# State-space and attention token mixer followed by grouped top-two mixture of experts

A Trainium2 kernel in raw Bass, and a series of changes to it. Each change is traced through the code, then its result is given.

The kernel normalises 512 tokens, projects them, and runs a state-space scan over 16 state tiles and chunked attention, whose gated outputs are merged in `mg` and projected by `w_out` onto the residual `xr`. A router then picks two experts per token, and Pool scatters their records into `lists` and loads them back as `lst`. The expert phase handles 32 experts in a software pipeline: Pool gathers token rows into `xe`, the Tensor engine turns and multiplies them, the Scalar and Vector engines evacuate PSUM into `oe`, and Pool scatters `oe` into `yrow`. Records sit in four `rc` slots, and `xe` and `oe` have two halves each. Explicit semaphores that count experts order their reuse; if an expert has more than 128 tokens, `overflow` runs further rounds.

## The inputs

The reference program's inputs, by name, type and shape:

~~~text
x: float32 [1, 512, 1024]
g_mix: float32 [1, 1024]
w_in: float32 [1, 1024, 3328]
q_norm: float32 [1, 64]
k_norm: float32 [1, 64]
ssm_lambda_re: float32 [1, 32, 64]
ssm_lambda_im: float32 [1, 32, 64]
ssm_log_step: float32 [1, 32]
ssm_b_re: float32 [1, 32, 64, 16]
ssm_b_im: float32 [1, 32, 64, 16]
ssm_c_re: float32 [1, 32, 16, 64]
ssm_c_im: float32 [1, 32, 16, 64]
ssm_d: float32 [1, 32, 16]
ssm_w_glu: float32 [1, 512, 512]
ssm_b_glu: float32 [1, 512]
attn_sinks: float32 [1, 8]
w_ssm_proj: float32 [1, 512, 1024]
w_attn_proj: float32 [1, 512, 1024]
w_out: float32 [1, 1024, 1024]
g_ffn: float32 [1, 1024]
w_group_router: float32 [1, 1024, 4]
b_group_router: float32 [1, 4]
w_expert_router: float32 [1, 4, 1024, 8]
b_expert_router: float32 [1, 4, 8]
w_expert_gate: float32 [1, 4, 8, 1024, 256]
w_expert_up: float32 [1, 4, 8, 1024, 256]
w_expert_down: float32 [1, 4, 8, 256, 1024]
~~~

## The kernel

This version passes the check below. Parts that the changes do not touch are left out, as marked.

~~~python
from contextlib import ExitStack
import numpy as np
import concourse.bass as bass
from concourse import mybir
F32 = mybir.dt.float32
I32 = mybir.dt.int32
ALU = mybir.AluOpType
ACT = mybir.ActivationFunctionType
AX = mybir.AxisListType
P = 128
D = 1024
KD = D // P
T = 512
TT = T // P
CH = 512
NG, SG, NS = 32, 16, 64
ST = NG * NS // P
NH, HD = 8, 64
NKV = 2
PAIRS = NH // 2
QKV = NH * HD + 2 * NKV * HD
CHUNK = 64
NC = T // CHUNK
W_IN = CH + QKV + 2 * D
COLS = 256
BLOCK = KD * COLS
RING = 4
NGRP, EPG = 4, 8
NE = NGRP * EPG
DE = 256
SLOTS = 4
NR = NGRP + NE
EPS = 1e-6
MAGIC = 12582912.0
TWO_PI = 6.283185
NONE = 4096
LN2_HI, LN2_LO = 0.693359375, -2.12194440e-4
C_ID, C_TRI, C_ONE = 0, 128, 256
C_T = 384
C_ROPE = C_T + T
C_GL = C_ROPE + TT * 32
C_I4 = C_GL + 4
C_I8 = C_I4 + NGRP
C_E = C_I8 + EPG
C_REC = C_E + NE
C_Q = C_REC + TT * 8
C_N = C_Q + 1
# ... lines 48 to 71 left out
class Order:
    def __init__(self, eng, sem):
        self.eng, self.sem, self.n = eng, sem, 0
    def mark(self, ins):
        self.n += 1
        ins.then_inc(self.sem, 1)
        return self.n
    def wait(self, n=None):
        self.eng.wait_ge(self.sem, self.n if n is None else n)
    def link(self, ins):
        self.mark(ins)
        self.wait()
class Banks:
    def __init__(self):
        self.used = [0] * 8
        self.of = {}
        self.turn = 0
    def take(self, key, bank=None):
        if bank is None:
            bank = 5 + self.turn % 3
            self.turn += 1
        self.of[key] = (bank, self.used[bank])
        self.used[bank] += 1
def slot_work(t):
    if t < 4:
        return [("qkv", 3 * t + i) for i in range(3)]
    return [("gate", t - 4)]
# ... lines 99 to 143 left out
def weight_blocks():
    blocks = [("in", c) for c in range(W_IN // COLS)]
    blocks += [("glu", 0), ("ssm", 0), ("att", 0), ("ssm", 1), ("att", 1)]
    return blocks + [("out", c) for c in range(D // COLS)]
def last_use(kind, c):
    if kind == "in":
        return ("u", 2 * c + 1) if c < 2 else ("qkv", 4 * c - 5) if c < 5 else ("gate", 2 * c - 9)
    return ("o", TT - 1, 1) if kind == "out" else ("glu", 3) if kind == "glu" else (kind, 4 * c + 3)
def build(nc, x, g_mix, w_in, q_norm, k_norm, lam_re, lam_im, log_step, b_re, b_im, c_re, c_im,
# ... lines 153 to 158 left out
    with ExitStack() as ctx:
        def sb(name, shape, dt=F32):
            return ctx.enter_context(nc.sbuf_tensor(name, [P, *shape], dt))
        def sem(name):
            return ctx.enter_context(nc.semaphore(name))
        pb = [ctx.enter_context(nc.psum_tensor(f"bank{i}", [P, 512], F32)) for i in range(8)]
# ... lines 165 to 170 left out
        gates = sb("gates", [2 * KD, T])
        slot0 = sb("slot0", [3 * BLOCK])
        slot1 = sb("slot1", [3 * BLOCK])
        slot2 = sb("slot2", [3 * BLOCK])
        qT = sb("qT", [PAIRS, T])
        kT = sb("kT", [NKV, CHUNK + T])
        v_mid = sb("v_mid", [NC // 2 - 1, NKV * HD])
        par = sb("par", [40, ST])
        g1 = sb("g1", [KD])
        g2 = sb("g2", [KD])
        dsk = sb("dsk", [4])
        bgl = sb("bgl", [4])
        qkn = sb("qkn", [2, HD])
        snk = sb("snk", [PAIRS])
        wr = sb("wr", [KD, NR])
        brt = sb("brt", [NR])
        small = sb("small", [64])
        soft = sb("soft", [2, 8, PAIRS])
        nrm = sb("nrm", [4, NH + NKV])
        bgh = sb("bgh", [4])
        none = sb("none", [512], I32)
        rc = sb("rc", [SLOTS, 4], I32)
        to = sb("to", [SLOTS], I32)
        idx = sb("idx", [TT, 2], I32)
        most = sb("most", [1], I32)
        ident = cst[:, C_ID:C_ID + P]
        tri = cst[:, C_TRI:C_TRI + P]
        ones = cst[:, C_ONE:C_ONE + P]
        tpos = cst[:, C_T:C_T + T]
        s5 = slot0[:, :].rearrange("p (n t) -> p n t", t=T)
        turn, rot = s5[:, 0], s5[:, 1]
        sin_t = [s5[:, 2], s5[:, 3]]
        cos_t = [s5[:, 4], s5[:, 5]]
        pr = [s5[:, 6 + n] for n in range(4)]
        st_re, st_im = s5[:, 10], s5[:, 11]
        raw_b = [slot0[:, 256 * n:256 * n + 256].rearrange("p (t h) -> p t h", h=SG) for n in range(2)]
        raw_c = [slot0[:, 512 + 256 * n:768 + 256 * n].rearrange("p (q s) -> p q s", s=NS) for n in range(2)]
        blk_b = [slot0[:, 1024 + 512 * n:1536 + 512 * n].rearrange("p (t g h) -> p t g h", g=2, h=SG)
                 for n in range(2)]
        blk_c = [slot0[:, 2048 + 512 * n:2560 + 512 * n].rearrange("p (q g s) -> p q g s", g=2, s=NS)
                 for n in range(2)]
        tmp_b = [slot0[:, 3072 + 256 * n:3328 + 256 * n].rearrange("p (t h) -> p t h", h=SG) for n in range(4)]
        qkv = slot1[:, 0:TT * QKV].rearrange("p (t c) -> p t c", c=QKV)
        kdup = slot1[:, 3072:4096].rearrange("p (t v r d) -> p t v r d", v=NKV, r=2, d=HD)
        prob = [slot1[:, 3072 + 512 * n:3584 + 512 * n].rearrange("p (h k) -> p h k", k=P) for n in range(2)]
        prT = [slot1[:, 4096 + 512 * n:4608 + 512 * n].rearrange("p (h k) -> p h k", k=P) for n in range(2)]
        sqk = slot1[:, 4096:4096 + 640]
        ropet = [slot1[:, 4736:4864], slot1[:, 4864:4928]]
        ropes = [slot1[:, 4928:5056], slot1[:, 5056:5120]]
        bw = slot1[:, 5120:6144].rearrange("p (q r s) -> p q r s", r=2, s=P)
        uT = slot2[:, 0:2048].rearrange("p (c t) -> p c t", t=T)
        yT = slot2[:, 2048:4096].rearrange("p (c t) -> p c t", t=T)
        y2 = slot2[:, 4096:6144].rearrange("p (c t) -> p c t", t=T)
        mg = gates
        sgl = xs[:, 0, :].rearrange("p (n t) -> p n t", t=T)
        mtmp = xs[:, 1, :].rearrange("p (n t) -> p n t", t=T)
        junk = qT[:, 0:2, :].rearrange("p a b -> p (a b)")
        quarter = cst[:, C_Q:C_Q + 1]
        rt = kT[:, :, :].rearrange("p a b -> p (a b)")
        lg = rt[:, 0:144].rearrange("p (t n) -> p t n", n=NR)
        goh = rt[:, 144:160].rearrange("p (t n) -> p t n", n=NGRP)
# ... lines 232 to 243 left out
        xeT = gf[:, 2048:4096].rearrange("p (n k c) -> p n k c", n=2, c=P)
        oe = gf[:, 4096:6144].rearrange("p (n d) -> p n d", d=D)
        hid = gf[:, 6144:6656].rearrange("p (n f) -> p n f", f=DE)
        sg = gf[:, 6656:7168].rearrange("p (n f) -> p n f", f=DE)
        hidT = gf[:, 7168:7680].rearrange("p (n j c) -> p n j c", n=2, c=P)
        lst = gf[:, 7680:8192].bitcast(I32).rearrange("p (i f) -> p i f", f=4)
        eslot = [slot0[:, :], slot1[:, :], slot2[:, :],
                 ring[:, 0:3, :].rearrange("p a b -> p (a b)")]
        hrow = nc.dram_tensor("normed_rows", (T, D), F32, kind="Internal").ap()
        lists = nc.dram_tensor("expert_lists", (T * NE, 4), I32, kind="Internal").ap()
        yrow = nc.dram_tensor("expert_rows", (2 * T, D), F32, kind="Internal").ap()
# ... lines 255 to 263 left out
        blk_done = sem("blk_done")
        turns, whole, rot_done, cs_done = sem("turns"), sem("whole_turns"), sem("rot_done"), sem("cs_done")
        prod_done, in_done = sem("rotated_products"), sem("rotated_inputs")
        out_prod, st_done, st_used = sem("state_products"), sem("states_done"), sem("states_used")
        sq_done, qk_done = sem("qk_squares"), sem("qk_normed")
        v_moved = sem("v_moved")
        y_act = sem("y_activated")
        m_done, p_exp, p_done = sem("max_done"), sem("probs_exp"), sem("probs_done")
        y2_done, mg_done = sem("glu_done"), sem("merged_done")
        ssq2_done, rstd2_done, xs2_done = sem("ssq2"), sem("rstd2"), sem("xs2_done")
        row_out = [sem(f"row{n}_stored") for n in range(2)]
        kt_zero, none_set, lists_set = sem("kt_zero"), sem("none_set"), sem("lists_set")
        dexp_in, dexp_out = sem("router_exp_in"), sem("router_exp_out")
        both_done, rec_done, most_done = sem("both_done"), sem("rec_done"), sem("most_done")
        listed, lst_in = sem("listed"), sem("lst_in")
        gu_in = [sem(f"gate_up{s}_loaded") for s in range(SLOTS)]
        dn_in = [sem(f"down{s}_loaded") for s in range(SLOTS)]
        rc_ready, to_ready, dma_begun = sem("record_ready"), sem("result_row_ready"), sem("indirect_dma_begun")
        xe_in = [sem(f"xe{n}_gathered") for n in range(2)]
        xt_full, xt_out = sem("xt_full"), sem("xt_out")
        gu_done, silu_done, hid_done = sem("gate_up_done"), sem("silu_done"), sem("hid_done")
        ht_full, ht_out, dn_done = sem("hidT_full"), sem("hidT_out"), sem("down_done")
        oe_act, oe_dve = sem("oe_act"), sem("oe_dve")
        sc_done = [sem(f"rows{n}_scattered") for n in range(2)]
        moe_done, y_in, out_ready, stored = sem("moe_done"), [sem(f"y_in{t}") for t in range(TT)], \
            sem("out_ready"), sem("stored")
        late = [(dsk[:, :], ssm_d.rearrange("(q g) h -> (g h) q", q=4)),
                (bgl[:, :], b_glu.rearrange("(q p) -> p q", p=P)),
                (g2[:, :], g_ffn.rearrange("(p k) -> p k", k=KD)),
                (qkn[:, 0, :], q_norm.unsqueeze(0).broadcast_to([P, HD])),
                (qkn[:, 1, :], k_norm.unsqueeze(0).broadcast_to([P, HD])),
                (snk[0:HD, :], sinks.rearrange("(a b) -> b a", b=2)[0:1, :].broadcast_to([HD, PAIRS])),
                (snk[HD:P, :], sinks.rearrange("(a b) -> b a", b=2)[1:2, :].broadcast_to([HD, PAIRS])),
# ... lines 297 to 303 left out
        def read_out(eng, key):
            b, n = of[key]
            eng.wait_ge(free[b], n + 1)
        def filled(eng, key):
            b, n = of[key]
            eng.wait_ge(full[b], n + 1)
            return pb[b]
        def states_read(eng, t):
            if t % 4 == 3:
                filled(eng, ("y", t // 4))
            else:
                eng.wait_ge(st_used, t + 1 - (t + 1) // 4)
        def wait(eng, s, value):
            if not isinstance(value, int) or value > 0:
                eng.wait_ge(s, value)
        def expert_steps(eng, step):
            for j in range(1, 5):
                step(j // 4, j % 4)
            with eng.Fori(0, 6) as r:
                for j in range(5, 9):
                    step(r + j // 4, j % 4)
            for j in range(29, 32):
                step(j // 4, j % 4)
        def overflow(eng, step):
            eng.wait_ge(most_done, 1)
            count = eng.value_load(most[0:1, 0:1], min_val=0, max_val=T)
            with eng.If(count > P):
                with eng.Fori(1, T // P) as q:
                    with eng.Fori(0, NE // 4) as r:
                        for u in range(4):
                            step(q * 8 + r, u, r * 4 + u)
        @block.sync
        def _(sp):
            for tt in range(TT):
                sp.dma_start(xr[:, tt, :], x[0, tt * P:(tt + 1) * P, :]).then_inc(x_in[tt], 16)
            w_rows = w_in.rearrange("(p k) n -> p k n", k=KD)
            o_rows = w_out.rearrange("(k p) n -> p k n", p=P)
            eg = w_eg.rearrange("g e (p k) f -> (g e) p (k f)", k=KD)
            eu = w_eu.rearrange("g e (p k) f -> (g e) p (k f)", k=KD)
            ed = w_ed.rearrange("g e (p j) d -> (g e) p (j d)", j=2)
            def weights(n, u, e):
                i = n * 4 + u
                wait(sp, gu_done, i - 3)
                sp.dma_start(eslot[u][:, 0:BLOCK], eg[e]).then_inc(gu_in[u], 16)
                sp.dma_start(eslot[u][:, BLOCK:2 * BLOCK], eu[e]).then_inc(gu_in[u], 16)
                wait(sp, dn_done, i - 3)
                sp.dma_start(eslot[u][:, 2 * BLOCK:], ed[e]).then_inc(dn_in[u], 16)
            for n, (kind, c) in enumerate(blocks):
                s = n % RING
                if n >= RING:
                    filled(sp, last_use(*blocks[n - RING]))
                if kind == "in":
                    src = w_rows[:, :, c * COLS:(c + 1) * COLS]
                elif kind == "out":
                    src = o_rows[:, :, c * COLS:(c + 1) * COLS]
                else:
                    w = {"glu": w_glu, "ssm": w_ssm, "att": w_att}[kind]
                    src = w.rearrange("(k p) n -> p k n", p=P)[:, :, c * 512:(c + 1) * 512]
                dst = ring[:, s, :].rearrange("p (k n) -> p k n", k=src.shape[1])
                sp.dma_start(dst, src).then_inc(ring_in[s], 16)
            sp.wait_ge(mg_done, KD)
            weights(0, 0, 0)
            weights(0, 1, 1)
            weights(0, 2, 2)
            filled(sp, ("o", TT - 1, 1))
            weights(0, 3, 3)
            with sp.Fori(1, NE // 4) as r:
                for u in range(4):
                    weights(r, u, r * 4 + u)
            overflow(sp, weights)
            sp.wait_ge(moe_done, 1)
            ys = [slot0[:, 2048 * t:2048 * (t + 1)] for t in range(3)] + [slot1[:, 0:2048]]
            for tt in range(TT):
                sp.dma_start(ys[tt].rearrange("p (c d) -> p c d", c=2),
                             yrow.rearrange("(c t p) d -> t p c d", c=2, p=P)[tt]).then_inc(y_in[tt], 16)
            for tt in range(TT):
                sp.wait_ge(out_ready, tt + 1)
                sp.dma_start(out[0, tt * P:(tt + 1) * P, :], xr[:, tt, :]).then_inc(stored, 16)
            sp.wait_ge(stored, 16 * TT)
        @block.gpsimd
        def _(pool):
            order = Order(pool, pool_order)
            pool.memset(kT[:, :, 0:CHUNK], 0.0).then_inc(kt_zero, 1)
            pool.memset(none[:, :], NONE).then_inc(none_set, 1)
            pool.wait_ge(none_set, 1)
            pool.dma_start(lists.rearrange("(p n) f -> p (n f)", p=P), none[:, :]).then_inc(lists_set, 16)
            for t in range(ST):
# ... lines 391 to 393 left out
                pool.tensor_tensor(pr[2], pr[2], pr[3], ALU.subtract).then_inc(in_done, 1)
                pool.wait_ge(out_prod, 2 * t + 1)
                if t:
                    states_read(pool, t - 1)
                pool.tensor_tensor(st_re, pr[0], pr[2], ALU.subtract).then_inc(st_done, 1)
                pool.wait_ge(out_prod, 2 * t + 2)
                pool.tensor_tensor(st_im, pr[1], pr[3], ALU.add).then_inc(st_done, 1)
            pool.wait_ge(lists_set, 16)
            pool.wait_ge(rec_done, 1)
            for tt in range(TT):
                for c in range(2):
                    pool.indirect_dma_start(lists, bass.IndirectOffsetOnAxis(idx[:, tt, c:c + 1], 0),
                                            rec[:, tt, c, :].bitcast(I32), None,
                                            bounds_check=T * NE - 1, oob_is_err=False).then_inc(listed, 16)
            pool.wait_ge(listed, 16 * 2 * TT)
            pool.dma_start(lst.rearrange("p (q e) f -> p q (e f)", e=NE),
                           lists.rearrange("(q p e) f -> p q (e f)", q=T // P, e=NE)).then_inc(lst_in, 16)
            pool.wait_ge(lst_in, 16)
            for n in range(2):
                pool.wait_ge(row_out[n], 32)
            last_token, last_result = pool.to_reg(T - 1), pool.to_reg(2 * T - 1)
            def gather(n, u):
                i = n * 4 + u
                h = u % 2
                wait(pool, xe_in[h], (n * 2 + (u // 2) - 1) * 16)
                wait(pool, hid_done, i - 3)
                pool.tensor_copy(rc[:, u, :], lst[:, i, :] if isinstance(i, int) else
                                 lst[:, bass.ds(i, 1), :].rearrange("p a f -> p (a f)")).then_inc(rc_ready, 1)
                pool.wait_ge(rc_ready, i + 1)
                wait(pool, xt_full, i - 1)
                pool.sem_inc(dma_begun, 1)
                pool.indirect_dma_start(xe[:, h, :], None, hrow, bass.IndirectOffsetOnAxis(rc[:, u, 0:1], 0),
                                        bounds_check=last_token, oob_is_err=False).then_inc(xe_in[h], 16)
            def scatter(n, u):
                i = n * 4 + u
                wait(pool, sc_done[u % 2], (n * 2 + (u // 2) - 1) * 16)
                pool.tensor_copy(to[:, u:u + 1], lst[:, i, 1:2] if isinstance(i, int) else
                                 lst[:, bass.ds(i, 1), 1:2].rearrange("p a f -> p (a f)")).then_inc(to_ready, 1)
                pool.wait_ge(to_ready, i + 1)
                pool.wait_ge(oe_act, i + 1)
                pool.wait_ge(oe_dve, i + 1)
                pool.sem_inc(dma_begun, 1)
                pool.indirect_dma_start(yrow, bass.IndirectOffsetOnAxis(to[:, u:u + 1], 0), oe[:, u % 2, :], None,
                                        bounds_check=last_result, oob_is_err=False).then_inc(sc_done[u % 2], 16)
            def step(n, u):
                if not (isinstance(n, int) and n * 4 + u + 2 >= NE):
                    gather(n + (u + 2) // 4, (u + 2) % 4)
                scatter(n if u else n - 1, (u - 1) % 4)
            gather(0, 0)
            gather(0, 1)
            gather(0, 2)
            expert_steps(pool, step)
            scatter(7, 3)
            for h in range(2):
                pool.wait_ge(sc_done[h], 16 * NE // 2)
            def more(n, u, e):
                gather(n, u)
                scatter(n, u)
                pool.wait_ge(sc_done[u % 2], (n * 2 + (u // 2) + 1) * 16)
            overflow(pool, more)
            pool.memset(none[0:1, 0:1], 0).then_inc(moe_done, 1)
        @block.scalar
        def _(act):
            order = Order(act, act_order)
            def evac(key, dst, src, func=ACT.Copy, **kw):
                b, n = of[key]
                act.wait_ge(full[b], n + 1)
                act.activation(dst, src, func, **kw).then_inc(free[b], 1)
# ... lines 462 to 501 left out
            def table(t):
                act.wait_ge(turns, t + 1)
                act.activation(turn, turn, ACT.Copy, bias=-MAGIC).then_inc(whole, 1)
                act.wait_ge(rot_done, t + 1)
                if t >= 2:
                    act.wait_ge(out_prod, 2 * (t - 2) + 2)
                act.activation(sin_t[t % 2], rot, ACT.Sin, scale=TWO_PI)
                order.link(act.activation(rot, rot, ACT.Abs))
                act.activation(cos_t[t % 2], rot, ACT.Sin, scale=-TWO_PI, bias=quarter).then_inc(cs_done, 1)
            def dense(key):
                b = pb[of[key][0]]
                if key[0] == "qkv":
                    blk, tt = divmod(key[1], TT)
                    evac(key, qkv[:, tt, blk * COLS:(blk + 1) * COLS], b[:, 0:COLS])
                else:
                    evac(key, gates[:, key[1], :], b[:, :], ACT.Tanh, scale=0.5)
# ... lines 518 to 572 left out
            for tt in range(TT):
# ... lines 574 to 576 left out
                if tt >= 2:
                    for half in range(2):
                        filled(act, ("hT", tt - 2, half))
                    act.wait_ge(row_out[tt % 2], 16)
                act.activation(xs[:, tt % 2, :], xr[:, tt, :], ACT.Copy,
                               scale=small[:, 32 + tt:33 + tt]).then_inc(xs2_done, 1)
                act.wait_ge(xs2_done, tt + 1)
                act.dma_start(hrow[tt * P:(tt + 1) * P, :], xs[:, tt % 2, :]).then_inc(row_out[tt % 2], 16)
            act.wait_ge(dexp_in, 1)
            act.activation(gtm, gtm, ACT.Exp)
            act.activation(st4[6], st4[6], ACT.Exp).then_inc(dexp_out, 1)
            def silu(n, u):
                i = n * 4 + u
                act.wait_ge(gu_done, i + 1)
                wait(act, hid_done, i - 1)
                act.activation(sg[:, u % 2, :], gu[u % 2][:, 0:DE], ACT.Silu).then_inc(silu_done, 1)
            def hidT_out(n, u):
                i = n * 4 + u
                act.wait_ge(ht_full, i + 1)
                wait(act, dn_done, i - 1)
                act.activation(hidT[:, u % 2, :, :], hb[:, 0:DE].rearrange("p (j c) -> p j c", c=P),
                               ACT.Copy).then_inc(ht_out, 1)
            def half_out(n, u):
                i = n * 4 + u
                act.wait_ge(dn_done, i + 1)
                wait(act, sc_done[u % 2], (n * 2 + (u // 2)) * 16)
                act.activation(oe[:, u % 2, 512:D], ob[1][:, :], ACT.Copy).then_inc(oe_act, 1)
            def step(n, u):
                p, v = (n, u - 1) if u else (n - 1, 3)
                hidT_out(p, v)
                silu(n, u)
                half_out(p, v)
# ... lines 609 to 612 left out
            def more(n, u, e):
                silu(n, u)
                hidT_out(n, u)
                half_out(n, u)
            overflow(act, more)
        @block.vector
        def _(dve):
            order = Order(dve, dve_order)
            link, mark = order.link, order.mark
            def rsqrt(y, v, t, done=None):
                link(dve.tensor_scalar(y.bitcast(I32), v.bitcast(I32), -0.5, 1597463007.0, ALU.mult, ALU.add))
                for n in range(3):
                    link(dve.tensor_tensor(t, y, y, ALU.mult))
                    link(dve.scalar_tensor_tensor(t, t, -0.5, v, ALU.mult, ALU.mult))
                    ins = dve.scalar_tensor_tensor(y, t, 1.5, y, ALU.add, ALU.mult)
                    if n == 2 and done is not None:
                        ins.then_inc(done, 1)
                    else:
                        link(ins)
# ... lines 632 to 655 left out
            rsqrt(small[:, 8:12], small[:, 16:20], small[:, 20:24], rstd_done)
            def rows_out(kind, tt, half, g):
                src = filled(dve, (kind, tt, half))[:, :].rearrange("p (k t) -> p k t", t=P)
                ks = slice(4 * half, 4 * half + 4)
                dve.tensor_tensor(hT[:, ks, tt * P:(tt + 1) * P], src,
                                  g[:, ks].unsqueeze(2).broadcast_to([P, 4, P]), ALU.mult
                                  ).then_inc(free[of[(kind, tt, half)][0]], 1)
            dve.wait_ge(gain_in, 16)
            for tt in range(TT):
# ... lines 665 to 670 left out
            mark(dve.tensor_tensor(t2, li, li, ALU.mult))
            link(dve.tensor_scalar(ar, ar, -1.0, None, ALU.add))
            link(dve.tensor_tensor(den, t1, t2, ALU.add))
            mark(dve.reciprocal(den, den))
# ... lines 675 to 688 left out
            mark(dve.tensor_tensor(tmp_b[2], raw_b[1], fr3, ALU.mult))
            link(dve.tensor_tensor(tmp_b[3], raw_b[0], fi3, ALU.mult))
            for g in range(2):
                h = slice(g * NS, (g + 1) * NS)
                dve.tensor_tensor(blk_b[0][h, :, g, :], tmp_b[0][h], tmp_b[1][h], ALU.subtract)
                dve.tensor_tensor(blk_b[1][h, :, g, :], tmp_b[2][h], tmp_b[3][h], ALU.add)
            dve.wait_ge(cst_in, 16)
            for g in range(2):
                for n in range(2):
                    ins = dve.tensor_scalar(blk_c[n][:, :, g, :], raw_c[n],
                                            cst[:, C_GL + 2 * n + g:C_GL + 2 * n + g + 1], None, ALU.mult)
            ins.then_inc(blk_done, 1)
            def turns_of(t):
                if t == 0:
                    dve.wait_ge(blk_done, 1)
                else:
                    dve.wait_ge(rot_done, t)
                dve.tensor_scalar(turn, tpos, cyc[:, t:t + 1], MAGIC, ALU.mult, ALU.add).then_inc(turns, 1)
            def rot_of(t):
                dve.wait_ge(whole, t + 1)
                wait(dve, cs_done, t)
                dve.scalar_tensor_tensor(rot, tpos, cyc[:, t:t + 1], turn, ALU.mult, ALU.subtract).then_inc(rot_done, 1)
            def y_of(q):
                src = filled(dve, ("y", q))
                dve.scalar_tensor_tensor(yT[:, q, :], uT[:, q, :], dsk[:, q:q + 1], src[:, :], ALU.mult, ALU.add
                                         ).then_inc(free[4], 1)
            def qk_norm(tt):
                dve.wait_ge(sq_done, tt + 1)
                link(dve.tensor_reduce(nrm[:, 0, :], sqk.rearrange("p (h d) -> p h d", d=HD), AX.X, ALU.add))
                link(dve.tensor_scalar(nrm[:, 1, :], nrm[:, 0, :], 1.0 / HD, EPS, ALU.mult, ALU.add))
                rsqrt(nrm[:, 2, :], nrm[:, 1, :], nrm[:, 3, :])
                qk = qkv[:, tt, 0:640].rearrange("p (h d) -> p h d", d=HD)
# ... lines 721 to 738 left out
            dve.wait_ge(late_in, 16 * len(late))
            dve.tensor_scalar(bgh[:, :], bgl[:, :], 0.5, None, ALU.mult)
            turns_of(0)
            rot_of(0)
            for t in range(ST):
# ... lines 744 to 749 left out
                if t:
                    dve.wait_ge(st_done, 2 * t)
                dve.tensor_tensor(pr[0], br[:, :], co, ALU.mult)
                dve.tensor_tensor(pr[1], bi[:, :], si, ALU.mult).then_inc(prod_done, 1)
                dve.tensor_tensor(pr[3], br[:, :], si, ALU.mult).then_inc(free[of[("bu", t, 0)][0]], 1)
                dve.tensor_tensor(pr[2], bi[:, :], co, ALU.mult).then_inc(free[of[("bu", t, 1)][0]], 1)
                decay = mag[:, t:t + 1].broadcast_to([P, T])
                dve.wait_ge(in_done, 2 * t + 1)
                z_re = mark(dve.tensor_tensor_scan(pr[1], decay, pr[0], 0.0, ALU.mult, ALU.add))
                dve.wait_ge(in_done, 2 * t + 2)
                z_im = mark(dve.tensor_tensor_scan(pr[3], decay, pr[2], 0.0, ALU.mult, ALU.add))
                order.wait(z_re)
                dve.tensor_tensor(pr[0], pr[1], co, ALU.mult)
                order.wait(z_im)
                dve.tensor_tensor(pr[2], pr[3], si, ALU.mult).then_inc(out_prod, 1)
                dve.wait_ge(out_prod, 2 * t + 1)
                dve.tensor_tensor(pr[1], pr[1], si, ALU.mult)
                dve.tensor_tensor(pr[3], pr[3], co, ALU.mult).then_inc(out_prod, 1)
                if t + 1 < ST:
                    rot_of(t + 1)
                if 4 <= t < 8:
                    qk_norm(t - 4)
                if t % 4 == 1 and t > 4:
                    y_of((t - 5) // 4)
            y_of(3)
            def maxima(c):
                lo = CHUNK if c == 0 else 0
                z = soft[:, c % 2]
                s = filled(dve, ("score", c))[:, :].rearrange("p (h k) -> p h k", k=P)
                link(dve.tensor_reduce(z[:, 0, :], s[:, :, lo:P], AX.X, ALU.max))
                link(dve.scalar_tensor_tensor(z[:, 1, :], z[:, 0, :], HD ** -0.5, snk[:, :], ALU.mult, ALU.max))
                dve.tensor_scalar(z[:, 2, :], z[:, 1, :], -1.0, None, ALU.mult)
                dve.tensor_tensor(z[:, 5, :], snk[:, :], z[:, 1, :], ALU.subtract).then_inc(m_done, 1)
            def normalise(c):
                lo = CHUNK if c == 0 else 0
                z = soft[:, c % 2]
                dve.wait_ge(p_exp, c + 1)
                link(dve.tensor_tensor(z[:, 6, :], z[:, 3, :], z[:, 4, :], ALU.add))
                link(dve.reciprocal(z[:, 7, :], z[:, 6, :]))
                pc = prob[c % 2][:, :, lo:P]
                dve.tensor_tensor(pc, pc, z[:, 7, :].unsqueeze(2).broadcast_to([P, PAIRS, P - lo]), ALU.mult
                                  ).then_inc(p_done, 1)
            def attended(c):
                src = filled(dve, ("pv", c))
                dve.tensor_copy(qT[:, :, c * CHUNK:(c + 1) * CHUNK],
                                src[:, 0:PAIRS * CHUNK].rearrange("p (h t) -> p h t", t=CHUNK)).then_inc(free[4], 1)
            maxima(0)
# ... lines 797 to 807 left out
            for j in range(KD):
# ... lines 809 to 814 left out
                read_out(dve, ("att", j))
                dve.tensor_tensor(mg[:, j, :], mg[:, j, :], mtmp[:, j % 2, :], ALU.add).then_inc(mg_done, 1)
            def residual(tt):
                for half in range(2):
                    src = filled(dve, ("o", tt, half))
                    xh = xr[:, tt, half * 512:(half + 1) * 512]
                    dve.scalar_tensor_tensor(xh, src[:, :], 0.5, xh, ALU.mult, ALU.add
                                             ).then_inc(free[of[("o", tt, half)][0]], 1)
                dve.wait_ge(ssq2_done, tt + 1)
                v = small[:, 40 + tt:41 + tt]
                link(dve.tensor_scalar(v, small[:, 24 + tt:25 + tt], 1.0 / D, EPS, ALU.mult, ALU.add))
                rsqrt(small[:, 32 + tt:33 + tt], v, small[:, 44 + tt:45 + tt], rstd2_done)
            def logits(tt):
                for half in range(2):
                    rows_out("hT", tt, half, g2)
                src = filled(dve, ("logit", tt))
                dve.tensor_tensor(lg[:, tt, :], src[:, 0:NR], brt[:, :], ALU.add).then_inc(free[4], 1)
# ... lines 832 to 837 left out
            def over(a, n):
                return a.unsqueeze(2).broadcast_to([P, TT, n])
            def first_best(v, one, tmp, iota, n, best, at):
                link(dve.tensor_reduce(best, v, AX.X, ALU.max))
                link(dve.tensor_tensor(one, v, over(best, n), ALU.is_equal))
                link(dve.scalar_tensor_tensor(tmp, one, -64.0, iota.unsqueeze(1).broadcast_to([P, TT, n]),
                                              ALU.mult, ALU.add))
                link(dve.tensor_reduce(at, tmp, AX.X, ALU.min))
                link(dve.tensor_tensor(one, tmp, over(at, n), ALU.is_equal))
# ... lines 847 to 856 left out
            for c in range(2):
                mark(dve.tensor_tensor(ohe[c].rearrange("p t (g e) -> p t g e", e=EPG),
                                       goh.unsqueeze(3).broadcast_to([P, TT, NGRP, EPG]),
                                       oh[c].unsqueeze(2).broadcast_to([P, TT, NGRP, EPG]), ALU.mult))
            order.wait()
            dve.tensor_tensor(both, ohe[0], ohe[1], ALU.add).then_inc(both_done, 1)
            mark(dve.tensor_copy(rec.bitcast(I32), cst[:, C_REC:C_Q].bitcast(I32).rearrange("p (t c f) -> p t c f", c=2, f=4)))
# ... lines 864 to 873 left out
            for c in range(2):
                mark(dve.tensor_tensor(ohe[c], ohe[c], place, ALU.mult))
            order.wait()
            for c in range(2):
                mark(dve.tensor_reduce(st4[8 + c], ohe[c], AX.X, ALU.add))
            order.wait()
            for c in range(2):
                ins = dve.tensor_copy(idx[:, :, c], st4[8 + c])
# ... lines 882 to 885 left out
            def rows_turned(n, u):
                i = n * 4 + u
                dve.wait_ge(xt_full, i + 1)
                wait(dve, gu_done, i - 1)
                for half in range(2):
                    ks = slice(4 * half, 4 * half + 4)
                    ins = dve.tensor_tensor(xeT[:, u % 2, ks, :], tb[half][:, :].rearrange("p (k c) -> p k c", c=P),
                                            g2[:, ks].unsqueeze(2).broadcast_to([P, 4, P]), ALU.mult)
                ins.then_inc(xt_out, 1)
            def hidden(n, u):
                i = n * 4 + u
                dve.wait_ge(silu_done, i + 1)
                dve.wait_ge(rc_ready, i + 1)
                wait(dve, ht_full, i - 1)
                dve.scalar_tensor_tensor(hid[:, u % 2, :], gu[u % 2][:, DE:2 * DE], rc[:, u, 2:3].bitcast(F32),
                                         sg[:, u % 2, :], ALU.mult, ALU.mult).then_inc(hid_done, 1)
            def half_out(n, u):
                i = n * 4 + u
                dve.wait_ge(dn_done, i + 1)
                wait(dve, sc_done[u % 2], (n * 2 + (u // 2)) * 16)
                dve.tensor_copy(oe[:, u % 2, 0:512], ob[0][:, :]).then_inc(oe_dve, 1)
            def step(n, u, last=False):
                if not (isinstance(n, int) and n * 4 + u + 1 >= NE):
                    rows_turned(n + (u + 1) // 4, (u + 1) % 4)
                hidden(n, u)
                half_out(n if u else n - 1, (u - 1) % 4)
# ... lines 912 to 916 left out
            def more(n, u, e):
                rows_turned(n, u)
                hidden(n, u)
                half_out(n, u)
# ... lines 921 to 928 left out
        def _(pe):
            def begin(key):
                b, n = of[key]
                if n:
                    pe.wait_ge(free[b], n)
                return pb[b]
            def end(key, ins):
                ins.then_inc(full[of[key][0]], 1)
            def weight(kind, c):
                n = block_at[(kind, c)]
                pe.wait_ge(ring_in[n % RING], 16 * (n // RING + 1))
                return ring[:, n % RING, :].rearrange("p (k n) -> p k n", k=KD if kind in ("in", "out") else 4)
            def product(dst, pairs):
                for n, (lhsT, rhs) in enumerate(pairs):
                    ins = pe.matmul(dst, lhsT, rhs, start=(n == 0), stop=(n == len(pairs) - 1))
                return ins
            def turn_rows(kind, tt, rows):
                for half in range(2):
                    b = begin((kind, tt, half))
                    for k in range(4):
                        ins = pe.transpose(b[:, k * P:(k + 1) * P], rows[:, 4 * half + k::KD], ident)
                    end((kind, tt, half), ins)
# ... lines 951 to 981 left out
            def inputs_of(t):
                rows = slice(32 * (t % 4), 32 * (t % 4) + 32)
                for ri in range(2):
                    key = ("bu", t, ri)
                    b = begin(key)
                    end(key, pe.matmul(b[:, :], bw[rows, t // 4, ri, :], uT[rows, t // 4, :], start=True, stop=True))
# ... lines 988 to 999 left out
            def dense(key):
                b = begin(key)
                if key[0] == "qkv":
                    blk, tt = divmod(key[1], TT)
                    w = weight("in", 2 + blk)
                    ins = product(b[:, 0:COLS], [(hT[:, k, tt * P:(tt + 1) * P], w[:, k, :]) for k in range(KD)])
                else:
                    w = weight("in", 5 + key[1] // 2)
                    cols = slice((key[1] % 2) * P, (key[1] % 2 + 1) * P)
                    ins = product(b[:, :], [(w[:, k, cols], hT[:, k, :]) for k in range(KD)])
                end(key, ins)
# ... lines 1011 to 1034 left out
            def scores(c):
                lo = CHUNK if c == 0 else 0
                b = begin(("score", c))
                for h in range(NH):
                    r = slice((h % 2) * HD, (h % 2 + 1) * HD)
                    ins = pe.matmul(b[r, (h // 2) * P + lo:(h // 2 + 1) * P], qT[r, h // 2, c * CHUNK:(c + 1) * CHUNK],
                                    kT[r, h // (NH // NKV), c * CHUNK + lo:c * CHUNK + P], start=True, stop=True)
                end(("score", c), ins)
            def turn_probs(c):
                lo = CHUNK if c == 0 else 0
                pe.wait_ge(p_done, c + 1)
                b = begin(("pT", c))
                for h in range(PAIRS):
                    ins = pe.transpose(b[0:P - lo, h * P:(h + 1) * P], prob[c % 2][:, h, lo:P], ident)
                end(("pT", c), ins)
# ... lines 1050 to 1088 left out
            def project(tt):
                for half in range(2):
                    for c in range(2):
                        weight("out", 2 * half + c)
                    s = block_at[("out", 2 * half)] % RING
                    w = ring[:, s:s + 2, :].rearrange("p c (k n) -> p c k n", k=KD)
                    b = begin(("o", tt, half))
                    end(("o", tt, half), product(b[:, :], [(hTm[:, k, tt * P:(tt + 1) * P], w[:, :, k, :])
                                                           for k in range(KD)]))
            def route(tt):
                pe.wait_ge(xs2_done, tt + 1)
                turn_rows("hT", tt, xs[:, tt % 2, :])
                for half in range(2):
                    read_out(pe, ("hT", tt, half))
                b = begin(("logit", tt))
                end(("logit", tt), product(b[:, 0:NR], [(hT[:, k, tt * P:(tt + 1) * P], wr[:, k, :]) for k in range(KD)]))
# ... lines 1105 to 1124 left out
            def turn_tile(n, u):
                i = n * 4 + u
                h = u % 2
                pe.wait_ge(xe_in[h], (n * 2 + (u // 2) + 1) * 16)
                wait(pe, xt_out, i)
                for k in range(KD):
                    ins = pe.transpose(tb[k // 4][:, (k % 4) * P:(k % 4 + 1) * P], xe[:, h, k::KD], ident)
                ins.then_inc(xt_full, 1)
            def gate_up(n, u):
                i = n * 4 + u
                pe.wait_ge(xt_out, i + 1)
                pe.wait_ge(gu_in[u], (n + 1) * 32)
                wait(pe, hid_done, i - 1)
                w = eslot[u][:, 0:2 * BLOCK].rearrange("p (m k f) -> p m k f", m=2, k=KD)
                product(gu[u % 2][:, :], [(xeT[:, u % 2, k, :], w[:, :, k, :]) for k in range(KD)]).then_inc(gu_done, 1)
            def turn_hidden(n, u):
                i = n * 4 + u
                pe.wait_ge(hid_done, i + 1)
                wait(pe, ht_out, i)
                for j in range(2):
                    ins = pe.transpose(hb[:, j * P:(j + 1) * P], hid[:, u % 2, j::2], ident)
                ins.then_inc(ht_full, 1)
            def down(n, u):
                i = n * 4 + u
                pe.wait_ge(ht_out, i + 1)
                pe.wait_ge(dn_in[u], (n + 1) * 16)
                wait(pe, oe_act, i)
                wait(pe, oe_dve, i)
                w = eslot[u][:, 2 * BLOCK:3 * BLOCK].rearrange("p (j d) -> p j d", j=2)
                for half in range(2):
# ... lines 1155 to 1157 left out
            def step(n, u):
                p, v = (n, u - 1) if u else (n - 1, 3)
                turn_hidden(p, v)
                if not (isinstance(n, int) and n * 4 + u + 1 >= NE):
                    turn_tile(n + (u + 1) // 4, (u + 1) % 4)
                gate_up(n, u)
                down(p, v)
# ... lines 1165 to 1170 left out
            def more(n, u, e):
                turn_tile(n, u)
                gate_up(n, u)
                turn_hidden(n, u)
                down(n, u)
            overflow(pe, more)
_INS = ["x", "g_mix", "w_in", "q_norm", "k_norm", "ssm_lambda_re", "ssm_lambda_im", "ssm_log_step",
# ... lines 1178 to 1180 left out
def kernel(**inputs):
# ... lines 1182 to 1191 left out
    for name, a in arrays.items():
        args.append(nc.dram_tensor(name, a.shape, mybir.dt.from_np(a.dtype), kind="ExternalInput").ap())
    out = nc.dram_tensor("out_x", (1, T, D), F32, kind="ExternalOutput").ap()
# ... lines 1195 to 1198 left out
~~~

## The check

Each version is built for the chip and then run in the instruction-level simulator with its race detector on. The run must end, and the outputs must be finite and agree with the reference within bounds. A version can fail by a data race (a PSUM bank conflict among them), a semaphore race, a deadlock, NaN or inf, wrong values, a read of memory that it has not written, or a refusal by the build. The simulator fills memory that was never written with NaN and refuses most reads of bytes that still belong to an earlier tile.

## Change 1, to the kernel above

~~~diff
--- before.py
+++ after.py
@@ -190,7 +190,6 @@
         bgh = sb("bgh", [4])
         none = sb("none", [512], I32)
         rc = sb("rc", [SLOTS, 4], I32)
-        to = sb("to", [SLOTS], I32)
         idx = sb("idx", [TT, 2], I32)
         most = sb("most", [1], I32)
         ident = cst[:, C_ID:C_ID + P]
@@ -278,7 +277,7 @@
         listed, lst_in = sem("listed"), sem("lst_in")
         gu_in = [sem(f"gate_up{s}_loaded") for s in range(SLOTS)]
         dn_in = [sem(f"down{s}_loaded") for s in range(SLOTS)]
-        rc_ready, to_ready, dma_begun = sem("record_ready"), sem("result_row_ready"), sem("indirect_dma_begun")
+        rc_ready, dma_begun = sem("rc_ready"), sem("indirect_dma_begun")
         xe_in = [sem(f"xe{n}_gathered") for n in range(2)]
         xt_full, xt_out = sem("xt_full"), sem("xt_out")
         gu_done, silu_done, hid_done = sem("gate_up_done"), sem("silu_done"), sem("hid_done")
@@ -415,25 +414,20 @@
             def gather(n, u):
                 i = n * 4 + u
                 h = u % 2
-                wait(pool, xe_in[h], (n * 2 + (u // 2) - 1) * 16)
                 wait(pool, hid_done, i - 3)
+                wait(pool, sc_done[h], (n * 2 + (u // 2) - 1) * 16)
                 pool.tensor_copy(rc[:, u, :], lst[:, i, :] if isinstance(i, int) else
                                  lst[:, bass.ds(i, 1), :].rearrange("p a f -> p (a f)")).then_inc(rc_ready, 1)
                 pool.wait_ge(rc_ready, i + 1)
                 wait(pool, xt_full, i - 1)
-                pool.sem_inc(dma_begun, 1)
                 pool.indirect_dma_start(xe[:, h, :], None, hrow, bass.IndirectOffsetOnAxis(rc[:, u, 0:1], 0),
-                                        bounds_check=last_token, oob_is_err=False).then_inc(xe_in[h], 16)
+                                        bounds_check=T - 1, oob_is_err=False).then_inc(xe_in[h], 16)
             def scatter(n, u):
                 i = n * 4 + u
-                wait(pool, sc_done[u % 2], (n * 2 + (u // 2) - 1) * 16)
-                pool.tensor_copy(to[:, u:u + 1], lst[:, i, 1:2] if isinstance(i, int) else
-                                 lst[:, bass.ds(i, 1), 1:2].rearrange("p a f -> p (a f)")).then_inc(to_ready, 1)
-                pool.wait_ge(to_ready, i + 1)
                 pool.wait_ge(oe_act, i + 1)
                 pool.wait_ge(oe_dve, i + 1)
                 pool.sem_inc(dma_begun, 1)
-                pool.indirect_dma_start(yrow, bass.IndirectOffsetOnAxis(to[:, u:u + 1], 0), oe[:, u % 2, :], None,
+                pool.indirect_dma_start(yrow, bass.IndirectOffsetOnAxis(rc[:, u, 1:2], 0), oe[:, u % 2, :], None,
                                         bounds_check=last_result, oob_is_err=False).then_inc(sc_done[u % 2], 16)
             def step(n, u):
                 if not (isinstance(n, int) and n * 4 + u + 2 >= NE):
~~~

The change removes `to` and `to_ready`, lets `scatter` take its row from `rc[:, u, 1:2]`, and has `gather` wait on `sc_done[h]` instead of `xe_in[h]`. Two things are to be checked: whether the scatter behind each `sc_done[h]` wait is issued earlier in Pool's order, and whether `rc[:, u, :]` stays unchanged until both `hidden` and the scatter have read it.

In Pool's `step`, expert j brings `gather` of j+2 and then `scatter` of j-1. So `gather` of expert i comes when scatters up to i-4 have been issued. Within its parity, expert i has index `n * 2 + u // 2`, hence the wait on `sc_done[h]` for `(n * 2 + (u // 2) - 1) * 16` counts scatters exactly up to i-4. For i = 4 it asks for 16, which scatter 0 gives. Scatter i-2 is not yet issued and cannot fill the count. The wait is always for work already issued, so Pool cannot block itself.

Slot `rc[:, u, :]` last held expert i-4. `hidden` of i-4 has read it once `hid_done` is i-3, and the scatter of i-4 has read it once the new wait passes; both stand before the `tensor_copy`. The dropped `xe_in` wait, for the gather of i-4, is implied too: `hidden` of i-4 follows, through `silu`, `gate_up` and `rows_turned`, the `turn_tile` of i-4, which waited for that gather. `xt_full` at i-1 still keeps the DMA off `xe[:, h, :]` until `turn_tile` of i-2 has read it. `scatter` reads `rc` after `rc_ready` reached i+1 in `gather`, so it finds its own record.

Verdict: it passes the check.

Result: the version passed the check.

## Change 2, on top of change 1

~~~diff
--- before.py
+++ after.py
@@ -277,7 +277,7 @@
         listed, lst_in = sem("listed"), sem("lst_in")
         gu_in = [sem(f"gate_up{s}_loaded") for s in range(SLOTS)]
         dn_in = [sem(f"down{s}_loaded") for s in range(SLOTS)]
-        rc_ready, dma_begun = sem("rc_ready"), sem("indirect_dma_begun")
+        rc_ready = sem("rc_ready")
         xe_in = [sem(f"xe{n}_gathered") for n in range(2)]
         xt_full, xt_out = sem("xt_full"), sem("xt_out")
         gu_done, silu_done, hid_done = sem("gate_up_done"), sem("silu_done"), sem("hid_done")
@@ -410,7 +410,6 @@
             pool.wait_ge(lst_in, 16)
             for n in range(2):
                 pool.wait_ge(row_out[n], 32)
-            last_token, last_result = pool.to_reg(T - 1), pool.to_reg(2 * T - 1)
             def gather(n, u):
                 i = n * 4 + u
                 h = u % 2
@@ -426,9 +425,8 @@
                 i = n * 4 + u
                 pool.wait_ge(oe_act, i + 1)
                 pool.wait_ge(oe_dve, i + 1)
-                pool.sem_inc(dma_begun, 1)
                 pool.indirect_dma_start(yrow, bass.IndirectOffsetOnAxis(rc[:, u, 1:2], 0), oe[:, u % 2, :], None,
-                                        bounds_check=last_result, oob_is_err=False).then_inc(sc_done[u % 2], 16)
+                                        bounds_check=2 * T - 1, oob_is_err=False).then_inc(sc_done[u % 2], 16)
             def step(n, u):
                 if not (isinstance(n, int) and n * 4 + u + 2 >= NE):
                     gather(n + (u + 2) // 4, (u + 2) % 4)
@@ -756,7 +754,6 @@
                 dve.tensor_tensor(pr[0], pr[1], co, ALU.mult)
                 order.wait(z_im)
                 dve.tensor_tensor(pr[2], pr[3], si, ALU.mult).then_inc(out_prod, 1)
-                dve.wait_ge(out_prod, 2 * t + 1)
                 dve.tensor_tensor(pr[1], pr[1], si, ALU.mult)
                 dve.tensor_tensor(pr[3], pr[3], co, ALU.mult).then_inc(out_prod, 1)
                 if t + 1 < ST:
~~~

The change removes `dma_begun`, passes the scatter bound as the integer `2 * T - 1`, and drops the Vector wait on `out_prod` before the second pair of products. Two things are to be checked: whether `pr[1]` is overwritten only after the product into `pr[0]` has read it, and whether the integer bound still makes the scatter skip rows that hold `NONE`.

Four Vector instructions follow the scans: into `pr[0]` from `pr[1]`, into `pr[2]` from `pr[3]`, then `pr[1]` in place and `pr[3]` in place. The reader of `pr[1]` and its overwriter have the `pr[2]` product between them. The reader of `pr[3]` and its overwriter have the `pr[1]` product between them. The Trainium skill's page on VectorE names one intervening instruction as enough to clear the stale read after a write that it measured on the chip; it says nothing of a write after a read or of the race detector, so for `pr[1]` and `pr[3]` here it makes the order only likely. `order.wait(z_re)` and `order.wait(z_im)` still cover the scans, and `out_prod` still rises by two per `t`, so Pool's waits for 2t+1 and 2t+2 are met.

`NONE` is 4096, and `none` fills every word of `lists` before the records are scattered. An unused record therefore reaches `rc[:, u, 1:2]` as 4096. The bound `2 * T - 1` is 1023, the last of the 1024 rows of `yrow`, and `oob_is_err=False` lets 4096 pass without a write. The scatter into `lists` takes `T * NE - 1` as a plain integer too. With both bounds integers, neither register has a use left in these two functions.

Verdict: it passes the check.

Result: the version passed the check.

## Change 3, on top of change 2

~~~diff
--- before.py
+++ after.py
@@ -336,7 +336,7 @@
             for tt in range(TT):
                 sp.dma_start(xr[:, tt, :], x[0, tt * P:(tt + 1) * P, :]).then_inc(x_in[tt], 16)
             w_rows = w_in.rearrange("(p k) n -> p k n", k=KD)
-            o_rows = w_out.rearrange("(k p) n -> p k n", p=P)
+            o_rows = w_out.rearrange("(p k) n -> p k n", k=KD)
             eg = w_eg.rearrange("g e (p k) f -> (g e) p (k f)", k=KD)
             eu = w_eu.rearrange("g e (p k) f -> (g e) p (k f)", k=KD)
             ed = w_ed.rearrange("g e (p j) d -> (g e) p (j d)", j=2)
~~~

The change regroups the rows of `w_out` in `o_rows` from `(k p)` to `(p k)`, so each partition loads `KD` consecutive rows. Two things are to be checked: whether each `o_rows` slice still has the shape and order in which `project` reads `ring`, and whether the row at partition `p`, index `k` is the feature that `hTm[:, k, :]` holds at partition `p`.

A slice of `o_rows` has 128 partitions, `KD` = 8 indices and 256 columns under either grouping, 2048 words, which is one `BLOCK` of `ring`. The out blocks are numbers 18 to 21, so they lie in slots 2, 3, 0 and 1. `project` takes two adjacent slots as `p c k n`, and `w[:, :, k, :]` gives 512 columns, one bank. Shape, column order and the waits on `ring_in` hold.

In `dense`, partition `p` of `gates[:, j, :]` is column 1280 + 128j + p of `w_in`, that is gate feature 128j+p. `mg = gates`, and the merge adds into `mg[:, j, :]` element by element, so the merged block `k` carries feature 128k+p. `project` contracts `hTm[:, k, ...]` with `w[:, :, k, :]` partition by partition, so `w` must hold row 128k+p of `w_out`. `(p k)` puts row 8p+k there. Partition 1 of block 0 pairs feature 1 with row 8. The two indices agree only for 127k = 7p, at features 0 and 1023. The other 1022 of 1024 features meet the wrong rows, and `residual` adds those sums to `xr`.

Verdict: it gives wrong values.

Result: the version gave wrong values.

~~~text
output 0 (1, 512, 1024): relative error 1.410e+00 (under 2e-2 is asked for); farthest at (0, 276, 740): 40.24266815185547 for -43.75761795043945
~~~
